# A change to a kernel

A Trainium2 kernel in raw Bass. Each change is traced through the code before it is run; then its result is given, and at the end why.

## The inputs

From the reference program:

~~~python
D_MODEL = 1024
BATCH = 1
SEQ = 1024
DEPTH = 1
MIX_WIDTH = D_MODEL
GLA_HEADS = 4
GLA_WIDTH = MIX_WIDTH // 2
GLA_DV = GLA_WIDTH // GLA_HEADS
GLA_DK = GLA_DV // 2
GLA_RANK = 16
GLA_TAU = 16.0
HG_HEADS = 4
HG_WIDTH = MIX_WIDTH - GLA_WIDTH
HG_DK = HG_WIDTH // HG_HEADS
HG_DV = HG_DK
CHUNK = 64
IN_SIZES = (GLA_HEADS * GLA_DK, GLA_HEADS * GLA_DK, GLA_WIDTH, GLA_WIDTH, GLA_RANK,
            HG_WIDTH, HG_WIDTH, HG_WIDTH, HG_WIDTH)
IN_COLS = GLA_HEADS * GLA_DK * 2 + GLA_WIDTH * 2 + GLA_RANK + HG_WIDTH * 4
N_GROUPS = 4
EXPERTS_PER_GROUP = 8
N_EXPERTS = N_GROUPS * EXPERTS_PER_GROUP
EXPERT_FF = D_MODEL // 4
TOP_K = 2
EPS = 1e-6
kernel_name = "hymba_gla_hgrn2_hmoe_adaln"
_drawn_inputs = setup_inputs
def setup_inputs(seed: int = 0) -> dict:
    key = jax.random.key(seed)
    ks = jax.random.split(key, 24)
    f32 = jnp.float32
    def nrm(k, shape, fan_in, mult=1.0):
        return jax.random.normal(k, shape, f32) * (mult * fan_in ** -0.5)
    L, D = DEPTH, D_MODEL
    return {
        "x": jax.random.normal(ks[0], (BATCH, SEQ, D), f32),
        "c": jax.random.normal(ks[1], (BATCH, D), f32),
        "w_ada": nrm(ks[2], (L, D, 6 * D), D, 0.5),
        "b_ada": 0.02 * jax.random.normal(ks[3], (L, 6 * D), f32),
        "norm1_g": 1.0 + 0.02 * jax.random.normal(ks[4], (L, D), f32),
        "w_in": nrm(ks[5], (L, D, IN_COLS), D),
        "gla_w_a2": nrm(ks[6], (L, GLA_RANK, GLA_HEADS * GLA_DK), GLA_RANK),
        "gla_b_a": 0.1 * jax.random.normal(ks[7], (L, GLA_HEADS * GLA_DK), f32),
        "gla_norm_g": 1.0 + 0.02 * jax.random.normal(ks[8], (L, GLA_DV), f32),
        "hg_norm_g": 1.0 + 0.02 * jax.random.normal(ks[9], (L, HG_DV), f32),
        "hg_lb_logits": 0.1 * jax.random.normal(ks[10], (L + 1, HG_WIDTH), f32),
        "w_out": nrm(ks[11], (L, MIX_WIDTH, D), MIX_WIDTH),
        "norm2_g": 1.0 + 0.02 * jax.random.normal(ks[12], (L, D), f32),
        "w_rg": nrm(ks[13], (L, D, N_GROUPS), D),
        "b_rg": 0.01 * jax.random.normal(ks[14], (L, N_GROUPS), f32),
        "w_re": nrm(ks[15], (L, D, N_EXPERTS), D),
        "b_re": 0.01 * jax.random.normal(ks[16], (L, N_EXPERTS), f32),
        "w_exp_gate": nrm(ks[17], (L, N_EXPERTS, D, EXPERT_FF), D),
        "w_exp_up": nrm(ks[18], (L, N_EXPERTS, D, EXPERT_FF), D),
        "w_exp_down": nrm(ks[19], (L, N_EXPERTS, EXPERT_FF, D), EXPERT_FF),
        "w_ada_final": nrm(ks[20], (D, 2 * D), D, 0.5),
        "b_ada_final": 0.02 * jax.random.normal(ks[21], (2 * D,), f32),
        "norm_f_g": 1.0 + 0.02 * jax.random.normal(ks[22], (D,), f32),
    }
def setup_inputs(seed=0):
    import zlib
    import numpy as np
    out = dict(_drawn_inputs(seed))
    spreads = {}
    factors = {'norm1_g': 5.477,
     'gla_b_a': 5.729,
     'gla_norm_g': 8.0,
     'hg_norm_g': 8.0,
     'hg_lb_logits': 4.004,
     'norm2_g': 5.421,
     'b_rg': 8.0,
     'b_re': 8.0,
     'norm_f_g': 8.839,
     'b_ada_final': 2.698}
    for name, (base, spread) in spreads.items():
        noise = np.random.default_rng([zlib.crc32(name.encode()), seed]).standard_normal(out[name].shape)
        drawn = base * np.exp(spread * noise) if base else spread * noise
        out[name] = __import__('jax').numpy.asarray(drawn.astype(out[name].dtype))
    for name, factor in factors.items():
        out[name] = (out[name] * factor).astype(out[name].dtype)
    return out
~~~

## The kernel

This version passes the check below. Parts that the changes do not touch are left out, as marked.

~~~python
from contextlib import ExitStack
import concourse.bass as bass
from concourse import mybir
F32 = mybir.dt.float32
F32R = mybir.dt.float32r
BF16 = mybir.dt.bfloat16
I32 = mybir.dt.int32
U32 = mybir.dt.uint32
U8 = mybir.dt.uint8
ALU = mybir.AluOpType
ACT = mybir.ActivationFunctionType
AX = mybir.AxisListType.X
P = 128
# ... lines 14 to 17 left out
LEVELS = [64, 32, 16, 8, 4]
NL = len(LEVELS)
KB = 1024
BASE = 16512
def layer_kernel(nc, x, c, w_ada, b_ada, norm1_g, w_in, gla_w_a2, gla_b_a, gla_norm_g, hg_norm_g,
                 hg_lb_logits, w_out, norm2_g, w_rg, b_rg, w_re, b_re, w_exp_gate, w_exp_up,
                 w_exp_down, w_ada_final, b_ada_final, norm_f_g, out):
    T, D = x.shape[1], x.shape[2]
    NT = T // P
    KD = D // P
    HALF = 512
# ... lines 29 to 39 left out
    GLA_UNITS, HG_UNITS = 2, 4
    UNITS = GLA_UNITS + HG_UNITS
    GQ, GK, GV, GG, GA_COL, HQ, HF, HI, HG = 0, 256, 512, 1024, 1536, 1552, 2064, 2576, 3088
    def is_gla(u):
        return u < GLA_UNITS
    def heads(u):
        return 2 if is_gla(u) else 1
    WSLOTS = 4
    chunk_col, chunk_slot, chunk_at = [], [], {}
    def k_chunks(u):
        if is_gla(u):
# ... lines 51 to 53 left out
    def v_chunks(u):
        if is_gla(u):
            return [("v0", GV + 2 * u * P), ("v1", GV + (2 * u + 1) * P)]
        h = u - GLA_UNITS
        return [("g0", HG + h * P), ("v0", HI + h * P)]
    def g_chunks(u):
        return [("g0", GG + 2 * u * P), ("g1", GG + (2 * u + 1) * P)]
    pairs = [(0, k_chunks(0)), (0, v_chunks(0)), (1, k_chunks(1)), (0, g_chunks(0)), (1, v_chunks(1)),
             (2, k_chunks(2)), (1, g_chunks(1)), (2, v_chunks(2))]
    for u in range(3, UNITS):
        pairs += [(u, k_chunks(u)), (u, v_chunks(u))]
    for i, (u, pair) in enumerate(pairs):
        for j, (name, col) in enumerate(pair):
            chunk_at[(u, name)] = len(chunk_col)
            chunk_col.append(col)
            chunk_slot.append(2 * (i % 2) + j)
    jobs = []
    def k_jobs(u):
        if is_gla(u):
            if u == 0:
                return [("q", 0), ("k", 0), ("ga", 0), ("q", 1), ("k", 1), ("ga", 1), ("a", 0), ("a", 1)]
            return [("q", 0), ("q", 1), ("k", 0), ("k", 1), ("a", 0), ("a", 1)]
        return [("f", 0), ("f", 1), ("q", 0), ("q", 1)]
    def woven_jobs(u):
        return [("q", 0), ("q", 1)] if u > GLA_UNITS else []
    def ahead_jobs(u):
        return [j for j in k_jobs(u) if j not in woven_jobs(u)]
    def gv_jobs(u):
        return [("gv", i) for i in range(NT // 2)]
    def gate_jobs(u):
        return [("gv", i) for i in range(NT // 2, NT)] if is_gla(u) else []
    def gv_names(u, i):
        if is_gla(u):
            return ["v0", "v1"] if i < NT // 2 else ["g0", "g1"]
        return ["g0", "v0"]
    ADA = {"sh1": (0, 0), "sc1": (0, D), "gt1": (0, 2 * D), "sh2": (0, 3 * D), "sc2": (0, 4 * D),
           "gt2": (0, 5 * D), "shf": (1, 0), "scf": (1, D)}
# ... lines 91 to 97 stand in the diff
        return [("row", v, 0), ("row", v, 1)]
    out_order = [("wo", 0)]
    for t in range(1, NT):
        out_order.append(("wo", t))
        if t == NT // 2 + 1:
            out_order.append(("lg", 0))
        out_order.append(("h2T", t - 1))
        if t == NT // 2 + 2:
            out_order.append(("lgT", 0))
        if t == NT // 2 + 3:
            out_order.append(("rank", 0))
    out_order += [("h2T", NT - 1), ("lg", 1), ("lgT", 1), ("rank", 1)]
    X_BANK = [2, 3, 4, 5, 6, 1, 2, 3, 4, 5, 6, 7, 2, 3, 4, 5]
    X_AHEAD = 6
    jobs += [(0,) + j for j in k_jobs(0)]
    jobs += [(0,) + j for j in gv_jobs(0)]
    for u in range(UNITS):
        if u + 1 < UNITS:
            jobs += [(u + 1,) + j for j in ahead_jobs(u + 1)]
        jobs += [("khT", u, 0), ("khT", u, 1)]
        gates = [(u,) + j for j in gate_jobs(u)]
        before_row = ROW_STEP.get(u, 0) // 4 if is_gla(u) else 0
        jobs += gates[:before_row] + row_jobs(UNIT_ADA[u]) + gates[before_row:]
        if u + 1 < UNITS:
            jobs += [(u + 1,) + j for j in woven_jobs(u + 1)]
            jobs += [(u + 1,) + j for j in gv_jobs(u + 1)]
        jobs += [("oT", u, h, g) for h in range(heads(u)) for g in range(2)]
    for kind, i in out_order:
        jobs += [(kind, i, 0), (kind, i, 1)] if kind in ("wo", "h2T") else [(kind, i)]
    number = {j: n for n, j in enumerate(jobs)}
    assert len(number) == len(jobs)
    steps, step_at = [], {}
    for u in range(UNITS):
        for t in range(NT):
            for h in range(heads(u)):
                step_at[(u, t, h)] = len(steps)
                steps.append((u, t, h))
    first_step = [step_at[(u, 0, 0)] for u in range(UNITS)] + [len(steps)]
    ITEMS = NL + 3
    with ExitStack() as ctx:
        def at(name, kb, shape, dt=F32):
            return nc.alloc_sbuf_tensor_at(name, shape, dt, offset=BASE + int(kb * KB))
# ... lines 140 to 155 left out
        XOR = at("XOR", 131, [P, P], I32)
        MT1 = at("MT1", 131.5, [P, P])
        MT2 = at("MT2", 132, [P, P])
        WH = at("WH", 64, [P, WSLOTS, KD, P], F32R)
        WF = at("WF", 80, [P, WSLOTS, KD, P])
        WL = at("WL", 80, [P, WSLOTS, KD, P], F32R)
        WOUT = at("WOUT", 64, [P, 8, D])
        Q = at("Q", 96, [P, 2, T])
        K = at("K", 104, [P, 2, T])
        FD = at("FD", 112, [P, T])
        B = at("B", 116, [P, T])
        GVB = at("GVB", 120, [P, NT, HALF])
        GVH = at("GVH", 120, [P, NT, 2 * P])
        AST = at("AST", 96, [P, 8, D])
        XT = at("XT", 96, [P, 2, D])
        XN = at("XN", 184, [P, 2, D])
        H2T = at("H2T", 104, [P, KD, HALF])
        XR = at("XR", 136, [P, NT, D])
        XL = at("XL", 136, [P, NL, T])
        BA = at("BA", 156, [P, T])
        BB = at("BB", 160, [P, T])
        QE = at("QE", 164, [P, T])
        KH = at("KH", 168, [P, NT, P])
        KHT = [at("KHTG", 172, [P, T]), at("KHTH", 128, [P, T])]
        O = at("O", 172, [P, 2, NT, P])
        GA = at("GA", 180, [RANK, T])
        OTS = [at(f"OTS{i}", kb, [P, HALF]) for i, kb in enumerate((180, 182, 204.25))]
        AR = at("AR", 184, [P, 2, D])
        ACC = at("ACC", 192, [P, D])
        IDENT = at("IDENT", 196, [P, P])
        ACCB = at("ACCB", 180, [P, D])
        GT1B = at("GT1B", 196.5, [P, D])
        MASK = at("MASK", 200.5, [P, NL + 1, P], U8)
# ... lines 189 to 195 stand in the diff
        UT = at("UT", 206.75, [P, P], BF16)
        small_at = [207.0]
        def small(name, shape, dt=F32):
            n = 1
            for s_ in shape[1:]:
                n *= s_
            h_ = at(name, small_at[0], shape, dt)
            small_at[0] += ((n * 4 + 31) // 32) * 32 / KB
            return h_
        GS1 = small("GS1", [P, KD])
        SH1 = small("SH1", [P, KD])
        GS2 = small("GS2", [P, KD])
        SH2 = small("SH2", [P, KD])
        GT1 = small("GT1", [P, KD])
        GT2 = small("GT2", [P, KD])
        SHC = small("SHC", [P, KD])
        GSC = small("GSC", [P, KD])
        CA = small("CA", [P, KD])
        LB = small("LB", [P, 3, HG_UNITS])
        BAN = small("BAN", [P, 2, GLA_UNITS])
        GN = small("GN", [P, 2])
        SS = small("SS", [P, 16])
        RR = small("RR", [P, 16])
        TA = small("TA", [P, 16])
        EBL = small("EBL", [P, NT])
        LBT = small("LBT", [P, 2, HG_UNITS])
        TICK = small("TICK", [P, 1])
        TOCK = small("TOCK", [P, 1])
        assert BASE + small_at[0] * KB <= nc.sbuf_usable_end
        SHF = at("SHF", 80, [P, D])
        GSF = at("GSF", 84, [P, D])
        XGT = at("XGT", 88, [P, 2, KD, C])
        YB = at("YB", 96, [P, 2, D])
# ... lines 229 to 281 left out
        PS = ctx.enter_context(nc.psum_tensor("PS", [P, 8 * HALF], F32))
        PJ = [PS[:, i * HALF:(i + 1) * HALF] for i in range(2)]
        LV = [PS[:, (2 + 2 * i) * HALF:(4 + 2 * i) * HALF] for i in range(2)]
        OP = [PS[:, (6 + i) * HALF:(6 + i) * HALF + P] for i in range(2)]
        def kht(u):
            return KHT[0] if is_gla(u) else KHT[1]
# ... lines 288 to 318 left out
        ar_used = sem("ar_used")
# ... lines 320 to 350 left out
        lv_ready = sem("lv_ready")
        at_ready = sem("at_ready")
# ... lines 353 to 420 left out
        def _(sp):
# ... lines 422 to 442 left out
            for u in range(UNITS):
# ... lines 444 to 453 left out
            sp.wait_ge(pj_ready, number[(UNITS - 1,) + gv_jobs(UNITS - 1)[-1]] + 1)
# ... lines 455 to 460 left out
            sp.wait_ge(e_mul, ITEMS * UNITS)
            for t in range(2):
                sp.dma_start(XT[:, t, :], x_rows[:, t, :]).then_inc(xt_in[t], 16)
            sp.wait_ge(pj_ready, number[("oT", UNITS - 1, 0, 1)] + 1)
# ... lines 465 to 473 left out
            sp.wait_ge(arow_st, 16 * UNITS)
# ... lines 475 to 515 left out
        def _(pool):
# ... lines 517 to 538 left out
            for v in UNIT_ADA:
                for k in range(KD):
                    if n >= 2:
                        pool.wait_ge(ar_used, n - 1)
# ... lines 543 to 548 left out
            pool.wait_ge(og_ready, UNITS)
# ... lines 550 to 644 left out
        def _(act):
# ... lines 646 to 656 left out
            def root_of(lo, hi, width):
                chain(A(TA[:, lo:hi], SS[:, lo:hi], ACT.Copy, scale=1.0 / width, bias=EPS))
                return A(RR[:, lo:hi], TA[:, lo:hi], ACT.Sqrt)
# ... lines 660 to 669 left out
            def high(u, name):
                n = chunk_at[(u, name)]
                slot = chunk_slot[n]
                act.wait_ge(w_raw[slot], 16 * chunk_slot[0:n + 1].count(slot))
                A(WH[:, slot], WF[:, slot], ACT.Copy).then_inc(wh_ready, 1)
            def highs(u, pair):
                for name, _ in pair:
# ... lines 677 to 689 left out
            def item(u, i):
                if i == NL + 1:
                    act.wait_ge(b_ready, 2 * u + 2)
                else:
                    act.wait_ge(e_sub, (ITEMS - 1) * u + min(i, NL + 1) + 1)
                if i < NL:
                    A(XL[:, i, :], XL[:, i, :], ACT.Exp).then_inc(e_exp, 1)
                elif i == NL:
                    chain(A(BB[:], BA[:], ACT.Exp, scale=-1.0))
                    A(BA[:], BA[:], ACT.Exp).then_inc(e_exp, 1)
                elif i == NL + 1:
                    A(QE[:], B[:], ACT.Exp).then_inc(e_exp, 1)
# ... lines 702 to 704 left out
            def k_evac(u, name, half):
                hs = slice(half * HALF, (half + 1) * HALF)
# ... lines 707 to 729 left out
            def log_gate(u):
                if is_gla(u):
# ... lines 732 to 743 left out
            def gv_evac(u, i):
# ... lines 745 to 747 left out
                tiles, part = slice(2 * (i % 4), 2 * (i % 4) + 2), i // 4
                dst = GVB[:, tiles, 2 * P * part:2 * P * (part + 1)] if is_gla(u) else GVH[:, tiles, :]
# ... lines 750 to 753 left out
            def row_evac(u):
# ... lines 755 to 758 left out
                for half in range(2):
                    f = evac(("row", UNIT_ADA[u], half))
                    n = number[("row", UNIT_ADA[u], half)]
# ... lines 762 to 788 left out
            highs(0, v_chunks(0))
# ... lines 790 to 792 left out
            its = {u: [lambda u=u, i=i: item(u, i) for i in range(ITEMS)] for u in range(UNITS)}
            gv_evac(0, 0)
            highs(1, k_chunks(1))
            for i in range(NL):
# ... lines 797 to 800 left out
            for u in range(UNITS):
                rest = its[u][NL:] if is_gla(u) else []
                if u + 1 < UNITS:
                    ks = ahead_jobs(u + 1)
                    if is_gla(u):
                        k_evac(u + 1, *ks[0])
                    for e in rest:
                        e()
                    if is_gla(u):
                        highs(u, g_chunks(u))
                    for j in ks[1 if is_gla(u) else 0:]:
                        k_evac(u + 1, *j)
                for g in range(2):
                    f = evac(("khT", u, g))
                    A(KH[:, 4 * g:4 * g + 4, :], PJ[number[("khT", u, g)] % 2].rearrange("p (t n) -> p t n", t=4),
                      ACT.Copy).then_inc(f, 1)
                nh = heads(u)
                gates = GVB[:, :, 2 * P:4 * P] if is_gla(u) else GVH[:, :, 0:P]
                if not is_gla(u):
                    A(gates, gates, ACT.Silu).then_inc(silu_g, 1)
                if u not in ROW_STEP:
                    row_evac(u)
                for n in range(first_step[u], first_step[u + 1]):
                    _, t, h = steps[n]
                    act.wait_ge(o_ready, n + 1)
                    A(O[:, h, t, :], OP[n % 2], ACT.Copy)
                    A(OP[n % 2], OP[n % 2], ACT.Square, accum_out=SS[:, h * NT + t:h * NT + t + 1]).then_inc(o_free, 1)
                    m = n - first_step[u]
                    if m == 0 and u + 1 < UNITS:
                        log_gate(u + 1)
                    if u == 0 and m == 3:
                        act.wait_ge(f_used, GLA_UNITS)
                    if is_gla(u) and m % 4 == 3:
                        gv_evac(u, NT // 2 + m // 4)
                    if m == ROW_STEP.get(u, 0) - 1:
                        row_evac(u)
                    if is_gla(u) and m == 9:
                        highs(u + 1, v_chunks(u + 1))
                    if not is_gla(u) and u + 1 < UNITS and m == 1:
                        highs(u + 1, v_chunks(u + 1))
                    if not is_gla(u) and u + 1 < UNITS and m % 4 == 3:
                        k_evac(u + 1, *woven_jobs(u + 1)[m // 4])
                if is_gla(u):
                    for _, i in gate_jobs(u):
                        n = number[(u, "gv", i)]
                        act.wait_ge(pj_free[n % 2], n // 2 + 1)
                    A(gates, gates, ACT.Silu).then_inc(silu_g, 1)
                act.wait_ge(o_free, first_step[u + 1])
                root_of(0, nh * NT, P).then_inc(rr_h, 1)
                column_load(u)
                if u + 1 < UNITS:
                    for e in its[u + 1][:NL]:
                        e()
                    act.wait_ge(og_ready, u + 1)
                    for _, i in gv_jobs(u + 1):
                        if u < UNITS - 2 and i < 2:
                            high(u + 2, k_chunks(u + 2)[i][0])
                        gv_evac(u + 1, i)
                        if i == 2 and not is_gla(u + 1):
                            for e in its[u + 1][NL:]:
                                e()
                for h in range(nh):
                    vb = 2 * u + h if is_gla(u) else 4 + u - GLA_UNITS
                    for g in range(2):
                        job = ("oT", u, h, g)
                        f = evac(job)
                        gain = GN[:, 0:1] if is_gla(u) else GN[:, 1:2]
                        if u == UNITS - 1:
                            A(OT[:, vb, g * HALF:(g + 1) * HALF], PJ[number[job] % 2], ACT.Copy, scale=gain).then_inc(f, 1)
                            continue
                        i = 2 * vb + g
                        if i >= 3:
                            act.wait_ge(ot_st[i % 3], 16 * (i // 3))
# ... lines 874 to 879 left out
            def route_exps(g):
                hs = slice(g * NT // 2, (g + 1) * NT // 2)
# ... lines 882 to 885 left out
            act.wait_ge(og_ready, UNITS)
# ... lines 887 to 941 left out
        def _(v_):
            V = nc.vector
            cnt = [0]
            def link(ins):
                cnt[0] += 1
                ins.then_inc(dve, 1)
                v_.wait_ge(dve, cnt[0])
            def inverse(lo, hi):
                r, m = RR[:, lo:hi], TA[:, lo:hi]
# ... lines 951 to 957 left out
            def add_slice(w, arrived, count, acc, k, used, n):
                v_.wait_ge(arrived, count)
# ... lines 960 to 966 left out
            def unit_slice():
                n = ada_n[0]
                ada_n[0] += 1
                if n > 0 and n % KD == 0:
                    v_.wait_ge(pj_ready, number[("row", UNIT_ADA[n // KD - 1], 1)] + 1)
                add_slice(AR[:, n % 2, :], ar_in[n % 2], 16 * (n // 2 + 1), ACC[:], n % KD, ar_used, n)
            def column(v, dst, gcol=None):
                v_.wait_ge(col_ready, EARLY.index(v) + 1)
                link(V.tensor_tensor(dst, COL[EARLY.index(v)], BCOL[:, list(ADA).index(v), :], ALU.add))
# ... lines 976 to 980 left out
            def later_column(i):
                v = UNIT_ADA[i]
                dst, gcol = COLUMN[v]
                v_.wait_ge(colv_in[i % 2], 16 * (i // 2 + 1))
                link(V.tensor_tensor(dst, dst, BCOL[:, list(ADA).index(v), :], ALU.add))
# ... lines 986 to 1001 left out
            def masks():
# ... lines 1003 to 1010 left out
                link(V.tensor_tensor(MASK[:, NL, :], MT1[:], MT2[:], ALU.mult))
# ... lines 1012 to 1015 left out
            def low(u, name):
                n = chunk_at[(u, name)]
                slot = chunk_slot[n]
                v_.wait_ge(wh_ready, n + 1)
                V.tensor_tensor(WL[:, slot], WF[:, slot], WH[:, slot].bitcast(F32), ALU.subtract).then_inc(wl_ready, 1)
            def lows(u, pair):
                for name, _ in pair:
                    low(u, name)
            def x_low(g):
                hs = slice(g * HALF, (g + 1) * HALF)
# ... lines 1026 to 1040 left out
            low(0, "q")
# ... lines 1042 to 1044 left out
            low(0, "k")
# ... lines 1046 to 1054 left out
            lows(0, v_chunks(0))
            def level(ap, s):
                return ap.rearrange("p (c a s) -> p c a s", a=2, s=s)
            def sub(u, i):
                if i < NL:
                    s = LEVELS[i]
                    x_, b_ = level(XL[:, i, :], s), level(B[:], s)
# ... lines 1062 to 1065 left out
                elif i == NL:
                    b_ = B[:].rearrange("p (c s) -> p c s", s=4)
                    V.tensor_tensor(BA[:].rearrange("p (c s) -> p c s", s=4), b_,
                                    b_[:, :, 1:2].to_broadcast([P, T // 4, 4]), ALU.subtract).then_inc(e_sub, 1)
                elif i == NL + 2:
# ... lines 1071 to 1073 left out
            def mul(u, i):
                v_.wait_ge(e_exp, ITEMS * u + i + 1)
                q_, k_ = Q[:, u % 2, :], K[:, u % 2, :]
                if i < NL:
                    s = LEVELS[i]
                    x_ = level(XL[:, i, :], s)
                    V.tensor_tensor(x_[:, :, 0, :], x_[:, :, 0, :], level(k_, s)[:, :, 0, :], ALU.mult)
                    V.tensor_tensor(x_[:, :, 1, :], x_[:, :, 1, :], level(q_, s)[:, :, 1, :], ALU.mult).then_inc(e_mul, 1)
                elif i == NL:
                    V.tensor_tensor(BB[:], BB[:], k_, ALU.mult)
                    V.tensor_tensor(BA[:], BA[:], q_, ALU.mult).then_inc(e_mul, 1)
                elif i == NL + 1:
                    V.tensor_tensor(QE[:], QE[:], q_, ALU.mult).then_inc(e_mul, 1)
                else:
                    V.tensor_tensor(kht(u)[:], kht(u)[:], k_, ALU.mult).then_inc(e_mul, 1)
            def decay_steps(u):
                def add():
                    v_.wait_ge(f_ready, u + 1)
                    V.tensor_tensor(FD[:].rearrange("p (t n) -> p t n", n=P), FD[:].rearrange("p (t n) -> p t n", n=P), SG,
                                    ALU.add).then_inc(f_used, 1)
                    v_.wait_ge(f_used, u + 1)
                def clamp():
                    link(V.tensor_scalar(FD[:], FD[:], -1.0 / 16.0, GMIN, ALU.mult, ALU.max))
                def arrived():
                    v_.wait_ge(kf_ready, u - GLA_UNITS + 1)
                    v_.wait_ge(lf_ready, u - GLA_UNITS + 2)
                def scan(half):
                    hs = slice(half * HALF, (half + 1) * HALF)
                    V.tensor_tensor_scan(B[:, hs], RESET[:, hs], FD[:, hs], 0.0, ALU.mult, ALU.add).then_inc(b_ready, 1)
                    v_.wait_ge(b_ready, 2 * u + half + 1)
                first = [add, clamp] if is_gla(u) else [arrived]
                return first + [lambda: scan(0), lambda: scan(1)]
            def attention_step(n):
                u, t, h = steps[n]
                rows = slice(64 * h, 64 * h + 64) if is_gla(u) else slice(0, P)
                lv, a = LV[n % 2], AT2[:, n % 2, :]
                v_.wait_ge(lv_ready, n + 1)
                if n >= 2:
                    v_.wait_ge(o_ready, n - 1)
                for l, s in enumerate(LEVELS):
                    src = lv[:, l * P:(l + 1) * P]
                    link(V.copy_predicated(level(a, s)[:, :, 1, :], level(MASK[:, l, :], s)[:, :, 1, :],
                                           level(src, s)[:, :, 1, :]))
                last = V.copy_predicated(a, MASK[:, NL, :], lv[:, NL * P:(NL + 1) * P])
                if t < NT - 1:
                    if t >= 1:
# ... lines 1120 to 1128 stand in the diff
                nh = heads(u)
                v_.wait_ge(rr_h, u + 1)
                v_.wait_ge(silu_g, u + 1)
                link(inverse(0, nh * NT))
                for h in range(nh):
                    for t in range(NT):
                        gate = GVB[:, t, (2 + h) * P:(3 + h) * P] if is_gla(u) else GVH[:, t, 0:P]
                        i = h * NT + t
                        last = V.scalar_tensor_tensor(out=O[:, h, t, :], in0=O[:, h, t, :], scalar=RR[:, i:i + 1],
                                                      in1=gate, op0=ALU.mult, op1=ALU.mult)
                last.then_inc(og_ready, 1)
            for part in decay_steps(0):
                part()
            v_.wait_ge(lf_ready, 1)
            link(V.tensor_tensor(LB[:, 1, :], LBT[:, 0, :], LBT[:, 1, :], ALU.add))
            link(V.reciprocal(LB[:, 1, :], LB[:, 1, :]))
            link(V.tensor_tensor(LB[:, 0, :], LBT[:, 0, :], LB[:, 1, :], ALU.mult))
            link(V.tensor_scalar(LB[:, 0, :], LB[:, 0, :], 4.3e-18, None, ALU.max))
            link(V.tensor_scalar(LB[:, 1, :], LB[:, 0, :], -1.0, 1.0, ALU.mult, ALU.add))
            link(V.tensor_scalar(LB[:, 2, :], LB[:, 1, :], -1.0, None, ALU.mult))
            lows(1, k_chunks(1))
            for i in range(NL):
                sub(0, i)
            for i in range(NL):
                mul(0, i)
            def remaining(u):
                sub(u, NL)
                sub(u, NL + 1)
                if u == 1:
                    v_.wait_ge(pj_ready, number[("oT", 0, heads(0) - 1, 1)] + 1)
                sub(u, NL + 2)
                for i in range(NL, ITEMS):
                    mul(u, i)
            remaining(0)
            for u in range(UNITS):
# ... lines 1164 to 1179 stand in the diff
                o_post(u)
                if u > 0:
                    later_column(u - 1)
                if u + 1 < UNITS:
                    for i in range(NL):
                        mul(u + 1, i)
                if u < UNITS - 2:
                    lows(u + 2, k_chunks(u + 2))
                if u + 1 < UNITS:
                    remaining(u + 1)
                if GLA_UNITS <= u < UNITS - 1:
                    for _ in range(SLICES_BETWEEN):
                        unit_slice()
            v_.wait_ge(gt1_in, 16)
            def residual(t):
                for half in range(2):
                    n = number[("wo", t, half)]
                    hs = slice(half * HALF, (half + 1) * HALF)
                    v_.wait_ge(pj_ready, n + 1)
                    V.tensor_tensor(X1[:, t, hs], PJ[n % 2], GT1B[:, hs], ALU.mult).then_inc(pj_free[n % 2], 1)
                    v_.wait_ge(pj_free[n % 2], n // 2 + 1)
                    if half == 0:
                        v_.wait_ge(xt_in[t % 2], 16 * (t // 2 + 1))
                    i = V.tensor_tensor(X1[:, t, hs], X1[:, t, hs], XT[:, t % 2, hs], ALU.add)
                i.then_inc(x1_ready, 1)
            def h2_evac(t):
                for half in range(2):
                    n = number[("h2T", t, half)]
                    v_.wait_ge(pj_ready, n + 1)
                    dst = H2T[:, 4 * half:4 * half + 4, t % 4 * P:(t % 4 + 1) * P]
                    ks = slice(4 * half, 4 * half + 4)
                    V.tensor_tensor(dst, PJ[n % 2].rearrange("p (k n) -> p k n", k=4),
                                    GS2[:, ks].rearrange("p (k a) -> p k a", a=1).to_broadcast([P, 4, P]),
# ... lines 1213 to 1224 left out
            def choose(g):
                hs = slice(g * TH, (g + 1) * TH)
# ... lines 1227 to 1275 left out
            def slots(g):
                hs = slice(g * TH, (g + 1) * TH)
# ... lines 1278 to 1284 left out
            for t in range(NT):
                residual(t)
                if t == 0:
                    later_column(UNITS - 1)
# ... lines 1289 to 1313 left out
            link(picked_slots(slice(0, NT), SLOT))
# ... lines 1315 to 1332 left out
            def xgt_evac(slot, scaled, count, done):
                for b in range(2):
                    dst = XGT[:, slot, 4 * b:4 * b + 4, :]
                    ks = slice(4 * b, 4 * b + 4)
# ... lines 1337 to 1339 left out
                v_.wait_ge(scaled, count)
                for b in range(2):
                    dst = XGT[:, slot, 4 * b:4 * b + 4, :]
                    ks = slice(4 * b, 4 * b + 4)
# ... lines 1344 to 1418 left out
        def _(pe):
            MM, TR = nc.tensor.matmul, nc.tensor.transpose
# ... lines 1421 to 1425 left out
            def evacuated(job):
                n = number[job]
                pe.wait_ge(pj_free[n % 2], n // 2 + 1)
            def col_job(v, acc, summed, count):
                pe.wait_ge(summed, count)
                ps = COL[EARLY.index(v)]
                for k in range(KD):
                    last = MM(ps[:, k:k + 1], acc[:, k::KD], ONESF[:, 0:1], start=True, stop=True)
                last.then_inc(col_ready, 1)
            def row_job(v, summed, count):
                pe.wait_ge(summed, count)
                for half in range(2):
                    ps = begin(("row", v, half))
                    MM(ps[0:1, :], ONESF[:, 0:1], ACC[:, half * HALF:(half + 1) * HALF], start=True,
                       stop=True).then_inc(pj_ready, 1)
# ... lines 1441 to 1454 left out
            for _ in range(2):
                MM(PJ[0], IDENT[:], XR[:, 0, 0:HALF], start=True, stop=True)
# ... lines 1457 to 1461 left out
            def product(ps, wh, wl, xh, xl, first, last):
                MM(ps, wh, xh, start=first, stop=False)
                MM(ps, wh, xl, start=False, stop=False)
                return MM(ps, wl, xh, start=False, stop=last)
            def k_job(u, name, half):
                hs = slice(half * HALF, (half + 1) * HALF)
                if name == "a":
                    if half == 0:
                        for h in range(2):
                            evacuated((0, "ga", h))
                    ps = begin((u, name, half))
                    MM(ps, WA2[:, u * P:(u + 1) * P], GA[:, hs], start=True, stop=True).then_inc(pj_ready, 1)
# ... lines 1474 to 1479 left out
                    ps = begin((u, name, half))
                for k in range(KD):
                    if (u, name) == (0, "q"):
                        pe.wait_ge(xl_ready, half * KD + k + 1)
                        if half == 0 and k == 2:
                            x_transposes(0, range(X_AHEAD, KD))
                    wh, wl = (WGH[:, k, :], WGL[:, k, :]) if name == "ga" else (WH[:, slot, k, :], WL[:, slot, k, :])
                    last = product(ps, wh, wl, HT[:, k, hs], HL[:, k, hs], k == 0, k == KD - 1)
                last.then_inc(pj_ready, 1)
            def q_part(u, part):
                half, first = part // 4, KD // 4 * (part % 4)
                hs = slice(half * HALF, (half + 1) * HALF)
                slot = chunk(u, "q")
                ps = begin((u, "q", half)) if part % 4 == 0 else PJ[number[(u, "q", half)] % 2]
                for k in range(first, first + KD // 4):
                    last = product(ps, WH[:, slot, k, :], WL[:, slot, k, :], HT[:, k, hs], HL[:, k, hs],
                                   k == 0, k == KD - 1)
                if part % 4 == 3:
                    last.then_inc(pj_ready, 1)
            def gv_job(u, i):
                for tt in range(2):
                    last = gv_half(u, i, tt)
                last.then_inc(pj_ready, 1)
            def gv_half(u, i, tt):
                s0 = min(chunk(u, name) for name in gv_names(u, i))
                n = number[(u, "gv", i)]
                ps = begin((u, "gv", i)) if tt == 0 else PJ[n % 2]
                ts = slice((2 * (i % 4) + tt) * P, (2 * (i % 4) + tt + 1) * P)
                dst = ps[:, 2 * tt * P:2 * (tt + 1) * P].rearrange("p (c n) -> p c n", c=2)
                for k in range(KD):
                    last = product(dst, HT[:, k, ts], HL[:, k, ts], WH[:, s0:s0 + 2, k, :],
                                   WL[:, s0:s0 + 2, k, :], k == 0, k == KD - 1)
# ... lines 1512 to 1542 stand in the diff
            k_job(0, "k", 0)
            x_transposes(1, range(X_AHEAD))
            k_job(0, "ga", 0)
            x_transposes(1, range(X_AHEAD, KD))
            for name, half in k_jobs(0)[3:]:
                k_job(0, name, half)
            for _, i in gv_jobs(0):
                gv_job(0, i)
            for u in range(UNITS):
                if u + 1 < UNITS:
                    for name, half in ahead_jobs(u + 1):
                        k_job(u + 1, name, half)
                pe.wait_ge(e_mul, ITEMS * (u + 1))
                for g in range(2):
                    ps = begin(("khT", u, g))
                    for t in range(4):
                        last = TR(ps[:, t * P:(t + 1) * P], kht(u)[:, (4 * g + t) * P:(4 * g + t + 1) * P], IDENT[:])
                    last.then_inc(pj_ready, 1)
# ... lines 1561 to 1583 stand in the diff
                        gv_job(u + 1, i)
                pe.wait_ge(og_ready, u + 1)
                for h in range(heads(u)):
                    for g in range(2):
                        ps = begin(("oT", u, h, g))
                        for t in range(4):
                            last = TR(ps[:, t * P:(t + 1) * P], O[:, h, 4 * g + t, :], IDENT[:])
                        last.then_inc(pj_ready, 1)
            for g in range(2):
                evacuated(("oT", UNITS - 1, 0, g))
            pe.wait_ge(wout_in, 16 * 8)
            pe.wait_ge(ot_in, 16 * 7)
            W = NG + NE
            def transpose_xn(t):
                pe.wait_ge(xn_ready, t + 1)
                for half in range(2):
                    ps = begin(("h2T", t, half))
                    for k in range(4):
                        last = TR(ps[:, k * P:(k + 1) * P], XN[:, t % 2, 4 * half + k::KD], IDENT[:])
                    last.then_inc(pj_ready, 1)
            for kind, i in out_order:
                if kind == "wo":
                    for half in range(2):
                        ps = begin(("wo", i, half))
                        for v in range(8):
                            last = MM(ps, OT[:, v, i * P:(i + 1) * P], WOUT[:, v, half * HALF:(half + 1) * HALF],
                                      start=(v == 0), stop=(v == 7))
                        last.then_inc(pj_ready, 1)
                elif kind == "h2T":
                    transpose_xn(i)
                elif kind == "lg":
                    pe.wait_ge(h2_ready, NT * (i + 1))
                    pe.wait_ge(wrt_in, 32)
                    ps = begin(("lg", i))
                    for k in range(KD):
                        last = MM(ps[0:W, :], WRT[:, k, :], H2T[:, k, :], start=(k == 0), stop=(k == KD - 1))
                    last.then_inc(pj_ready, 1)
                elif kind == "lgT":
                    evacuated(("lg", i))
# ... lines 1623 to 1626 left out
                else:
                    pe.wait_ge(mb_ready, i + 1)
                    ps = begin(("rank", i))
                    lo, hi = 4 * i, 4 * i + 4
                    last = MM(ps[:, 0:4 * NE], UT[:], MB[:, lo * NE:hi * NE], start=True, stop=False)
                    for j in range(1, hi):
                        a = max(lo, j)
                        last = MM(ps[:, (a - lo) * NE:4 * NE], ONEB[:], MB[:, (a - j) * NE:(hi - j) * NE],
                                  start=False, stop=(j == hi - 1))
                    if i == 1:
                        for t in range(NT):
                            last = MM(ps[:, 4 * NE:5 * NE], ONEB[:], MB[:, t * NE:(t + 1) * NE],
                                      start=(t == 0), stop=(t == NT - 1))
                    last.then_inc(pj_ready, 1)
            evacuated(("lgT", 1))
            evacuated(("rank", 1))
# ... lines 1643 to 1646 left out
            def gate_up(par, slot, done):
                for m in range(2):
                    for j in range(FB):
                        col = (m * FB + j) * C
                        for k in range(KD):
                            last = MM(GU[par][:, col:col + C], WGU[slot][:, m, k, j * P:(j + 1) * P],
                                      XGT[:, par, k, :], start=(k == 0), stop=(k == KD - 1))
                last.then_inc(done, 1)
            def down(par, slot, done):
                for half in range(2):
                    for j in range(FB):
                        last = MM(YP[par][0:C, half * HALF:(half + 1) * HALF], ATT[:, par, j, :],
# ... lines 1659 to 1699 left out
            for _ in range(13):
                MM(SQ[:, 0:HALF], IDENT[:], GSF[:, 0:HALF], start=True, stop=True)
            pe.wait_ge(diag_ready, 1)
            for t in range(NT):
# ... lines 1704 to 1708 left out
                for half in range(2):
                    hs = slice(half * HALF, (half + 1) * HALF)
                    if t >= SUM_ON_PE:
                        MM(YS[t % 3][:, half, :], IDENT[:], X1[:, t, hs], start=True, stop=False)
                    for k in range(2):
                        last = MM(YS[t % 3][:, half, :], DIAG[:, k, t, :], YG[t][:, k, hs],
# ... lines 1715 to 1734 left out
~~~

## The check

Each version is built for the chip and then run in the instruction-level simulator with its race detector on. The run must end, and the outputs must be finite and agree with the reference within bounds. A version can fail by a data race, a semaphore race, a deadlock, NaN or inf, wrong values, a read of memory that it has not written, or a refusal by the build. The simulator fills memory that was never written with NaN and refuses most reads of bytes that still belong to an earlier tile.

## Change 1, to the kernel above

~~~diff
--- before.py
+++ after.py
@@ -91,7 +91,7 @@
     EARLY = ["sc1", "sh1"]
     UNIT_ADA = ["gt1", "sh2", "sc2", "gt2", "shf", "scf"]
     ROW_STEP = {0: 12, 1: 8, UNITS - 1: 4}
-    SLICE_STEPS = {0: [0, 1, 2, 3, 4, 5, 6, 7, 12, 13, 14, 15], 1: [0, 1, 2, 3, 8, 9, 10, 11, 12, 13, 14, 15],
+    SLICE_STEPS = {0: [1, 1, 3, 5, 5, 7, 9, 9, 11, 13, 13, 15], 1: [1, 1, 3, 5, 5, 7, 9, 9, 11, 13, 13, 15],
                    2: [0, 1, 6, 7], 3: [0, 1, 6, 7], 4: [0, 1, 6, 7], 5: []}
     SLICES_BETWEEN = 4
     def row_jobs(v):
@@ -189,7 +189,7 @@
         GT2B = at("GT2B", 201.25, [P, D])
         RESET = at("RESET", 201.25, [P, T], U8)
         AT2 = at("AT2", 202.25, [P, 2, P])
-        S = at("S", 203.25, [P, 2, P])
+        S = [at("SA", 203.25, [P, 2, P]), at("SB", 199, [P, 2, P])]
         SG = GVB[:, :, 2 * P:3 * P]
         ONESF = at("ONESF", 206.25, [P, 1])
         AROW = at("AROW", 180, [1, D])
@@ -1120,9 +1120,9 @@
                         v_.wait_ge(o_ready, step_at[(u, t - 1, h)] + 1)
                     st = lv[rows, (NL + 1) * P:(NL + 2) * P]
                     if t == 0:
-                        last = V.tensor_copy(S[rows, 1, :], st)
+                        last = V.tensor_copy(S[h][rows, 1, :], st)
                     else:
-                        last = V.scalar_tensor_tensor(out=S[rows, (t + 1) % 2, :], in0=S[rows, t % 2, :],
+                        last = V.scalar_tensor_tensor(out=S[h][rows, (t + 1) % 2, :], in0=S[h][rows, t % 2, :],
                                                       scalar=EBL[rows, t:t + 1], in1=st, op0=ALU.mult, op1=ALU.add)
                 last.then_inc(at_ready, 1)
             def o_post(u):
@@ -1164,16 +1164,20 @@
                 if is_gla(u):
                     lows(u, g_chunks(u))
                     link(V.memset(AT2[:], 0.0))
+                    if u == 0:
+                        link(V.memset(S[0][64:P], 0.0))
+                        link(V.memset(S[1][0:64], 0.0))
                 later = decay_steps(u + 1) if u + 1 < UNITS else []
                 for n in range(first_step[u], first_step[u + 1]):
                     attention_step(n)
                     m = n - first_step[u]
-                    if u + 1 < UNITS and 2 <= m < 2 + len(later):
-                        later[m - 2]()
-                    if m in SLICE_STEPS[u]:
+                    at_m = (m - 3) // 2 if is_gla(u) else m - 2
+                    if 0 <= at_m < len(later) and (m % 2 or not is_gla(u)):
+                        later[at_m]()
+                    for _ in range(list(SLICE_STEPS[u]).count(m)):
                         unit_slice()
-                    if u + 1 < UNITS and m in ((10, 11) if is_gla(u) else (4, 5)):
-                        low(u + 1, v_chunks(u + 1)[m % 2][0])
+                    if u + 1 < UNITS and m in ((11, 13) if is_gla(u) else (4, 5)):
+                        low(u + 1, v_chunks(u + 1)[m // 2 - 5 if is_gla(u) else m - 4][0])
                 if u + 1 < UNITS:
                     for i in range(NL):
                         sub(u + 1, i)
@@ -1512,31 +1516,48 @@
                 return last
             def levels(n):
                 u, t, h = steps[n]
-                rows = slice(64 * h, 64 * h + 64) if is_gla(u) else slice(0, P)
                 ts = slice(t * P, (t + 1) * P)
                 if n >= 2:
                     pe.wait_ge(at_ready, n - 1)
                 lv = LV[n % 2]
                 for l in range(NL):
-                    MM(lv[:, l * P:(l + 1) * P], XL[rows, l, ts], XL[rows, l, ts], start=True, stop=True)
-                last = MM(lv[:, NL * P:(NL + 1) * P], BB[rows, ts], BA[rows, ts], start=True, stop=True)
+                    MM(lv[:, l * P:(l + 1) * P], XL[:, l, ts], XL[:, l, ts], start=True, stop=True)
+                last = MM(lv[:, NL * P:(NL + 1) * P], BB[:, ts], BA[:, ts], start=True, stop=True)
                 if n == first_step[u]:
                     for g in range(2):
                         evacuated(("khT", u, g))
                 if t < NT - 1:
-                    last = MM(lv[rows, (NL + 1) * P:(NL + 2) * P], KH[:, t, rows], values(u, t, h), start=True, stop=True)
+                    last = state_product(n)
                 last.then_inc(lv_ready, 1)
+            def state_product(n):
+                u, t, h = steps[n]
+                return MM(LV[n % 2][:, (NL + 1) * P:(NL + 2) * P], KH[:, t, :], values(u, t, h), start=True, stop=True)
+            def paired_levels(u, t):
+                n, ts = first_step[u] + 2 * t, slice(t * P, (t + 1) * P)
+                if n > 0:
+                    pe.wait_ge(at_ready, n)
+                for l in range(NL):
+                    for h in range(2):
+                        rows = slice(64 * h, 64 * h + 64)
+                        MM(LV[h][:, l * P:(l + 1) * P], XL[rows, l, ts], XL[rows, l, ts], start=True, stop=True)
+                for h in range(2):
+                    rows = slice(64 * h, 64 * h + 64)
+                    last = MM(LV[h][:, NL * P:(NL + 1) * P], BB[rows, ts], BA[rows, ts], start=True, stop=True)
+                    if t == NT - 1:
+                        last.then_inc(lv_ready, 1)
+                if t == 0:
+                    for g in range(2):
+                        evacuated(("khT", u, g))
             def values(u, t, h):
                 return GVB[:, t, h * P:(h + 1) * P] if is_gla(u) else GVH[:, t, P:2 * P]
             def output(n):
                 u, t, h = steps[n]
-                rows = slice(64 * h, 64 * h + 64) if is_gla(u) else slice(0, P)
                 pe.wait_ge(at_ready, n + 1)
                 if n >= 2:
                     pe.wait_ge(o_free, n - 1)
                 last = MM(OP[n % 2], AT2[:, n % 2, :], values(u, t, h), start=True, stop=(t == 0))
                 if t > 0:
-                    last = MM(OP[n % 2], QE[rows, t * P:(t + 1) * P], S[rows, t % 2, :], start=False, stop=True)
+                    last = MM(OP[n % 2], QE[:, t * P:(t + 1) * P], S[h][:, t % 2, :], start=False, stop=True)
                 last.then_inc(o_ready, 1)
             k_job(0, "q", 0)
             pe.wait_ge(xt_done, X_AHEAD)
@@ -1561,23 +1582,35 @@
                 for _, i in gv_jobs(u)[-2:]:
                     evacuated((u, "gv", i))
                 lo, hi = first_step[u], first_step[u + 1]
-                levels(lo)
-                if u not in ROW_STEP:
-                    row_job(UNIT_ADA[u], ar_used, KD * (u + 1))
-                for n in range(lo + 1, hi):
-                    levels(n)
-                    m = n - lo
-                    if not is_gla(u) and u + 1 < UNITS:
-                        q_part(u + 1, m - 1)
-                    if is_gla(u) and m % 2 == 1:
-                        last = gv_half(u, NT // 2 + m // 4, m // 2 % 2)
-                        if m % 4 == 3:
+                if is_gla(u):
+                    for t in range(NT):
+                        n = lo + 2 * t
+                        paired_levels(u, t)
+                        for h in range(2):
+                            if t > 0:
+                                output(n + h - 2)
+                            if t < NT - 1:
+                                state_product(n + h).then_inc(lv_ready, 1)
+                        if 2 * t == ROW_STEP[u]:
+                            row_job(UNIT_ADA[u], ar_used, KD * (u + 1))
+                        last = gv_half(u, NT // 2 + t // 2, t % 2)
+                        if t % 2 == 1:
                             last.then_inc(pj_ready, 1)
-                    output(n - 1)
-                    if m == ROW_STEP.get(u):
+                    output(hi - 2)
+                else:
+                    levels(lo)
+                    if u not in ROW_STEP:
                         row_job(UNIT_ADA[u], ar_used, KD * (u + 1))
-                if not is_gla(u) and u + 1 < UNITS:
-                    q_part(u + 1, NT - 1)
+                    for n in range(lo + 1, hi):
+                        levels(n)
+                        m = n - lo
+                        if u + 1 < UNITS:
+                            q_part(u + 1, m - 1)
+                        output(n - 1)
+                        if m == ROW_STEP.get(u):
+                            row_job(UNIT_ADA[u], ar_used, KD * (u + 1))
+                    if u + 1 < UNITS:
+                        q_part(u + 1, NT - 1)
                 output(hi - 1)
                 if u + 1 < UNITS:
                     for _, i in gv_jobs(u + 1):
~~~

### Trace

1. The hunks, in order.
   - `SLICE_STEPS[0]` and `[1]` become `[1, 1, 3, 5, 5, 7, 9, 9, 11, 13, 13, 15]`. This sets where VectorE calls `unit_slice` (AR, ACC, `ar_used`).
   - `S` becomes a list: SA at 203.25, SB at 199, 1 KiB per partition each.
   - The state update writes and reads `S[h]`.
   - In VectorE's unit loop, two memsets of S halves are added at u = 0. Decay steps move to odd m from 3, slices are counted per m, and `low` moves to m = 11 and 13.
   - In PE, `levels` takes full rows, and `state_product` and `paired_levels` are new (LV banks 2 to 5, `lv_ready`, `at_ready`). `output` uses all of QE and `S[h]`.
   - The PE unit loop for GLA units now runs by t, with the row job at `2 * t == ROW_STEP[u]`.

2. SB's bytes. SB spans 199 to 200 and GT1B spans 196.5 to 200.5, so they overlap. S[1] is used only in units 0 and 1. The GT1B load and any early tenant of that range stand in left-out lines, so this stays unsettled and carries no finding.

3. Do the zero halves hold? `output` contracts 128 rows of QE with `S[h]`. Rows 64:128 of S[0] and rows 0:64 of S[1] are cleared in both slots at u = 0, each under `link`. GLA writes touch only `S[h][rows, ...]`. HG units have h = 0 and rows 0:128, so S[0] is written whole at t = 0 (slot 1) before the t = 1 read. PE sees the memsets through `at_ready`. This closes.

4. Slot reuse in S. Step (t, h) writes slot (t+1)%2, last read by output (t-1, h), and `v_.wait_ge(o_ready, step_at[(u, t - 1, h)] + 1)` covers that. At t = 0 of unit 1, step 16 writes S[0] slot 1, last read by output 14; `o_ready >= 15` covers it. Step 17 waits for 16, which covers output 15.

5. PSUM in `paired_levels`. `first_step[u] + 2 * t` is even, so head h lands in LV[h]: head 0 in banks 2 and 3, head 1 in banks 4 and 5. The Trainium skill's PSUM page warns that two unsynchronized TensorE writes from different row tiles of one tiling mode into one bank × quadrant collide. Here rows 0:64 and rows 64:128 always go to different banks. Reuse: `pe.wait_ge(at_ready, n)` means steps 0 to n-1 are done, and these include both previous readers, n-2 and n-1. VectorE starts step n after `state_product(n)`, and PE then touches only the OP banks, bank 5 and PJ. This closes.

6. `lv_ready` counts. For t < 7 each state product gives one increment; at t = 7 each head's BB product gives one. That is 16 per GLA unit, as VectorE's `lv_ready >= n + 1` needs. MATMULs complete in program order per the Trainium skill's TensorE page, so an increment covers the earlier level products too.

7. Job order in PJ. Unit 0 has `before_row` = 12//4 = 3. PE finishes gates 4, 5 and 6 at t = 1, 3 and 5, runs the row job at t = 6, then starts gate 7. Unit 1 has `before_row` = 2: gates 4 and 5 are finished by t = 3, then comes the row at t = 4. Both match `number`.

8. Can unit 0 stall? PE's row job for "gt1" at t = 6 needs `ar_used >= 8`. Slices through m = 9 number 2+1+2+1+2 = 8. The ninth slice (n = 8) is at m = 11 and waits on `pj_ready` for row "gt1" half 1. PE reaches that row after `paired_levels(0, 6)`, which waits `at_ready >= 12`. `attention_step(11)` gives that twelfth increment before the slice call at m = 11. Row half 1 also needs gate 6 evacuated by ScalarE at m = 11, after output(11). PE issues output(11) at t = 6, ahead of the row job. Unit 0 passes.

9. ScalarE at u = 0, m = 3 waits `f_used >= 2`. VectorE's `add` for unit 1 now runs at m = 3 and needs `f_ready >= 2`. That comes from `log_gate(1)` at ScalarE's m = 0, after output(0), which PE issues at t = 1. From the printed lines there is no cycle; the body of `log_gate` is left out.

10. Does the same argument hold in unit 1? The slice counter enters at 12. The total confirms the start at zero: 12 + 12 + 3·4 in units 2 to 4 + 3·4 between = 48 = 6·KD.
    - m = 1: n = 12, 13.
    - m = 3: n = 14.
    - m = 5: n = 15, then n = 16.

    At n = 16, `n % KD == 0` holds, so VectorE executes `v_.wait_ge(pj_ready, number[("row", UNIT_ADA[1], 1)] + 1)`, the row of "sh2". This happens at m = 5.

11. Where does PE run that row? `ROW_STEP[1]` is still 8, so at t = 4. In that trip `paired_levels(1, 4)` comes first, with n = 16 + 8 = 24, and it waits `at_ready >= 24`. VectorE at m = 5 has finished steps 0 to 21, so `at_ready` is 22. That releases t = 3 (needs 22) but not t = 4. The missing increments come from steps 22 and 23, m = 6 and 7, which follow the blocked slice on VectorE's in-order queue.

12. Could `pj_ready` reach the count another way? It rises once per job in `number` order, all from PE, and every increment after gate 5 sits behind the blocked `paired_levels`. Half 1 of the row is exactly the job counted, so no other increment can stand in. PE waits for VectorE's step 23 and VectorE waits for PE's row: a cycle on every schedule. The replaced list `[0, 1, 2, 3, 8, ...]` put its fifth slice at m = 8. PE's old row job followed `levels(24)`, which needed `at_ready` 23, and `output(23)`, which needed 24; both were met before that slice's wait.

13. The remaining places, briefly. `low` at m = 11 and 13 gives index 11//2-5 = 0 and 13//2-5 = 1, so both chunks are covered in order. Four decay parts (unit 0) fall at m = 3, 5, 7, 9, and three (unit 1) at m = 3, 5, 7. In HG units m = 4 and 5 give indices 0 and 1.

14. Weighing. The SB/GT1B overlap is only possible and depends on unseen lines. The wait in unit 1 is certain: the seventeenth slice is placed at m = 5 while its row job lies beyond step m = 7. The forecast is a deadlock between VectorE and TensorE in GLA unit 1.

Verdict before the run: it deadlocks (chance of passing: 3 in 100).

### Result

The version deadlocked.

~~~text
DeadlockException: Deadlock detected!
simulate(): machine quiescent with 47 timeline(s) still parked — deadlock:
  core 0 I-1355: parked on SemWait { wait: SyncWait { sync_type: semaphore, id: 166, ant_name: Some("o_ready"), wait_mode: sem_ge_imm, wait_value: Some(23), wait_reg: None }, receive_overhead_ns: 8 }
  core 0 I-248: parked on SemWait { wait: SyncWait { sync_type: semaphore, id: 144, ant_name: Some("pj_ready"), wait_mode: sem_ge_imm, wait_value: Some(46), wait_reg: None }, receive_overhead_ns: 0 }
  core 0 I-2816: parked on SemWait { wait: SyncWait { sync_type: semaphore, id: 144, ant_name: Some("pj_ready"), wait_mode: sem_ge_imm, wait_value: Some(44), wait_reg: None }, receive_overhead_ns: 11 }
  core 0 I-529: parked on SemWait { wait: SyncWait { sync_type: semaphore, id: 126, ant_name: Some("ar_used"), wait_mode: sem_ge_imm, wait_value: Some(17), wait_reg: None }, receive_overhead_ns: 8 }
  core 0 I-6155: parked on SemWait { wait: SyncWait { sync_type: semaphore, id: 165, ant_name: Some("at_ready"), wait_mode: sem_ge_imm, wait_value: Some(24), wait_reg: None }, receive_overhead_ns: 29 }
[cut]
~~~

## Trying a fix

Steps 10 to 12 found it. TensorE is parked on `at_ready` 24, VectorE on `pj_ready` 44 (job 43, row "sh2" half 1), ScalarE on `o_ready` 23, Pool on `ar_used` 17. The visible message is cut. Unit 1's fifth slice must follow step m = 7.

~~~diff
--- before.py
+++ after.py
@@ -92,5 +92,5 @@
     UNIT_ADA = ["gt1", "sh2", "sc2", "gt2", "shf", "scf"]
     ROW_STEP = {0: 12, 1: 8, UNITS - 1: 4}
-    SLICE_STEPS = {0: [1, 1, 3, 5, 5, 7, 9, 9, 11, 13, 13, 15], 1: [1, 1, 3, 5, 5, 7, 9, 9, 11, 13, 13, 15],
+    SLICE_STEPS = {0: [1, 1, 3, 5, 5, 7, 9, 9, 11, 13, 13, 15], 1: [1, 1, 3, 5, 7, 7, 9, 9, 11, 13, 13, 15],
                    2: [0, 1, 6, 7], 3: [0, 1, 6, 7], 4: [0, 1, 6, 7], 5: []}
     SLICES_BETWEEN = 4
~~~

The fifth slice now follows `attention_step(23)`, so `at_ready` reaches 24. TensorE can issue output(23) and, once ScalarE evacuates gate 5 at m = 7, both row halves. Sixteen slices precede that row and the unit still has twelve. The remaining risk is SB at 199 inside GT1B's range, whose loads and earlier tenants are not printed; a race or overlap hidden by the early stop could still appear, but a pass is likelier. Chance of passing: 85 in 100.

The patched version passed the check.

The pass confirms that one list entry was the fault; it was not run on a chip. The patch cures the cycle and keeps the pairing, both S tensors and the odd-m placement, with the fifth slice two steps later. "Unit 1's fifth slice must follow step m = 7" holds only while `ROW_STEP[1]` stays 8. No further race or overlap showed, though the left-out tenants near SB remain unread.

## Why change 1 failed

The deciding rule comes from the code: a wait must not precede, on its own queue, the work that its release needs. Before the change, the fifth slice stood at m = 8, after every step that `levels(24)` and `output(23)` needed ahead of the row job. A chip would hang too, because the Trainium skill's PSUM page states that VectorE's queue is strict FIFO.

The trace in hindsight. The forecast was right, and steps 10 to 12 decided it. Step 2 rested on left-out lines for the bytes that SB shares with GT1B; step 9 left the body of `log_gate` open. The patched version keeps SB and those decay steps, so the pass closes both doubts for the simulator only. Step 8's finding that unit 0 gets through agrees with the run having reached unit 1, and the patched version keeps unit 0's list.

To carry over. When a change groups an engine's steps into pairs or moves interleaved work, recount every cross-engine wait placed between steps: list how many of the waiter's own later steps the releasing job first needs, separately for each unit, because one unit may pass while the next does not.
